# A change to a kernel

A Trainium2 kernel in raw Bass. Each change is traced through the code before it is run; then its result is given, and at the end why.

## The inputs

From the reference program:

~~~python
D_MODEL = 1024
BATCH = 1
SEQ = 256
DEPTH = 1
HEAD_DIM = 64
ROT_DIM = HEAD_DIM // 4
ROPE_THETA = 500000.0
NORM_EPS = 1e-6
NEG_INF = -1e30
BIG = 1e30
A_HEADS = 8
A_BLOCK = 256
A_TOPK = 3
A_QBLOCK = 64
B_HEADS = 8
B_KV_HEADS = 2
B_GROUP = B_HEADS // B_KV_HEADS
CMP_LEN = 32
CMP_STRIDE = 16
CMP_HIDDEN = 256
SLC_BLOCK = 64
SLC_TOPN = 16
WINDOW = 512
B_QBLOCK = 64
PEER_HEADS = 8
PEER_NKEYS = 128
PEER_N = PEER_NKEYS * PEER_NKEYS
PEER_QDIM = 256
PEER_HALF = PEER_QDIM // 2
PEER_TOPK = 16
PEER_CHUNK = 128
A_WIDTH = A_HEADS * HEAD_DIM
B_WIDTH = B_HEADS * HEAD_DIM
B_KV_WIDTH = B_KV_HEADS * HEAD_DIM
N_BRANCH = 2
IN_COLS = 3 * A_WIDTH + B_WIDTH + 6 * B_KV_WIDTH + 3 * B_HEADS + N_BRANCH * D_MODEL
DEPTH_2 = 2
N_MIXERS = 2
N_ATTN_LAYERS = (DEPTH_2 + 1) // 2
N_POOL_LAYERS = DEPTH_2 // 2
GRID_W = 64
EPS = 1e-6
N_HEADS = D_MODEL // HEAD_DIM
N_KV_HEADS = 4
GQA_GROUP = N_HEADS // N_KV_HEADS
Q_BLOCK = 128
ROPE_THETA_2 = 10000.0
ROPE_PAIRS = HEAD_DIM // 4
def setup_inputs(seed=0):
    out = dict(first_inputs(seed))
    for name, value in second_inputs(seed + 1).items():
        if name != "x":
            out[name + "_2"] = value
    return out
def setup_inputs(seed=0):
    import zlib
    import numpy as np
    out = dict(_drawn_inputs(seed))
    spreads = {}
    factors = {'b_merge': 2.994,
     'a_q_g': 4.592,
     'a_k_g': 3.921,
     'b_q_g': 3.898,
     'b_kc_g': 6.066,
     'b_ks_g': 5.519,
     'b_kw_g': 5.397,
     'cmp_pos_k': 4.72,
     'cmp_k_b1': 8.0,
     'cmp_k_b2': 8.0,
     'cmp_v_b1': 5.614,
     'cmp_v_b2': 3.386,
     'attn_norm_2': 4.946,
     'attn_q_gain_2': 8.0,
     'attn_k_gain_2': 7.574,
     'xattn_norm_2': 7.773,
     'mem_norm_2': 5.405,
     'ffn_conv_b_2': 3.004}
    for name, (base, spread) in spreads.items():
        noise = np.random.default_rng([zlib.crc32(name.encode()), seed]).standard_normal(out[name].shape)
        drawn = base * np.exp(spread * noise) if base else spread * noise
        out[name] = __import__('jax').numpy.asarray(drawn.astype(out[name].dtype))
    for name, factor in factors.items():
        out[name] = (out[name] * factor).astype(out[name].dtype)
    return out
~~~

## The kernel

This version passes the check below. Parts that the changes do not touch are left out, as marked.

~~~python
from contextlib import ExitStack
import numpy as np
import concourse.bass as bass
from concourse import mybir
F32 = mybir.dt.float32
F32R = mybir.dt.float32r
U32 = mybir.dt.uint32
BF16 = mybir.dt.bfloat16
ALU = mybir.AluOpType
ACT = mybir.ActivationFunctionType
AXX = mybir.AxisListType.X
P = 128
S = 256
T = S // P
D = 1024
KD = D // P
HD = 64
# ... lines 18 to 20 left out
A_HEADS = B_HEADS = 8
KV_HEADS = 2
# ... lines 23 to 28 left out
N_CMP = (S - CMP_LEN) // CMP_STRIDE + 1
# ... lines 30 to 65 left out
UNITS = weight_units()
UNIT = {name: n for n, name in enumerate(UNITS)}
# ... lines 68 to 71 left out
FIRST2 = UNIT[("xk", 1, 0)]
PRELOAD = 48
# ... lines 74 to 79 stand in the diff
    out = [(("win", n, t), "da"[t]) for n in range(N_WIN) for t in range(T)]
    out += [(("mg", 0), "a")] + [(("win2", kv), "d") for kv in range(2)]
    out += [(("mg", g), "a") for g in range(1, 4)]
# ... lines 83 to 92 stand in the diff
    out += [(("xk", 0, g), "a") for g in range(4)] + [(("ua", e), "a") for e in range(BEFORE - 1)]
# ... lines 94 to 109 left out
GROUPS = bank_groups()
GROUP = {name: q for q, (name, _) in enumerate(GROUPS)}
# ... lines 112 to 114 left out
    return who, sum(1 for _, w in GROUPS[:q + 1] if w == who)
# ... lines 116 to 118 left out
GAINS_OF = TURNS + ["pool"]
BY_FACTORS = ("norm1", "norm2", "ffn1")
FIRST_TURN = {0: (0, 0), 1: (1, 0), 2: (2, 0), 6: (2, 1), 3: (3, 0), 7: (3, 1), 4: (6, 0), 5: (7, 0)}
FIRST_SIGNALS = {0: 1, 1: 2, 2: 3, 6: 3, 3: 4, 7: 4, 4: 5, 5: 6}
IN_HALVES = 2
SPREAD = ("norm2", "ffn1")
# ... lines 125 to 128 left out
    def __init__(self, at=0):
        self.at = at
    def take(self, n):
        self.at += n
        return slice(self.at - n, self.at)
SM = Columns()
IDENT, EPSC, GAINS, IOTA = SM.take(P), SM.take(1), SM.take(len(GAINS_OF) * KD), SM.take(NKEYS)
SMALL1 = IOTA.start
CONV, BMERGE, PKEYS = SM.take(DEPTH2 * 2 * NF * 4), SM.take(2 * KD), SM.take(2 * NKEYS)
ROPE1, ROPE2 = SM.take(2 * T * 8), SM.take(2 * T * 2 * 16)
HG1, HC1, HG2 = SM.take(5 * ROT), SM.take(5), SM.take(2 * HD)
# ... lines 140 to 145 stand in the diff
            return ctx.enter_context(nc.sbuf_tensor(name, shape, dt))
        def sem(name):
            return ctx.enter_context(nc.semaphore(name))
        smalls = sb("smalls", [P, SM.at])
        stat = sb("stat", [P, 11])
        att = sb("att", [P, 3, 4, T])
        HT_room = sb("HT", [P, 2 * KD * S + 128], F32R)
# ... lines 153 to 169 left out
        HT = HT_at("norm1")
        ident = smalls[:, IDENT]
        iota = smalls[:, IOTA]
        eps = smalls[:, EPSC]
# ... lines 174 to 180 left out
        def area(t, cols, *dims, dt=None):
            v = t[:, cols.take(int(np.prod(dims)))]
            if dt is not None:
                v = v.bitcast(dt)
            names = " ".join(f"d{i}" for i in range(len(dims)))
            sizes = {f"d{i}": d for i, d in enumerate(dims)}
            return v.rearrange(f"p ({names}) -> p {names}", **sizes) if len(dims) > 1 else v
# ... lines 188 to 193 left out
        mgate = tensor(layer, "mgate", KD, 2, S)
# ... lines 195 to 198 left out
        inner = ExitStack()
# ... lines 200 to 206 stand in the diff
        blocksT = tensor(inner, "blocksT", 2, 2, 16, 2, N_CMP, dt=F32R)
        attn1 = tensor(inner, "attn1", 20 * S + 2048 + L1.at + 2000)
# ... lines 209 to 232 stand in the diff
        inner = ExitStack()
# ... lines 234 to 238 left out
        cmask = consts1[:, CMASK].rearrange("p (t n) -> p t n", t=T)
        cany = consts1[:, CANY]
        cpos = consts1[:, CPOS].rearrange("p (v k) -> p v k", v=2)
        cb1 = consts1[:, CB1].rearrange("p (v n) -> p v n", v=2)
# ... lines 243 to 248 stand in the diff
        memN = tensor(choice, "memN", T, D)
# ... lines 250 to 351 left out
        w_lo_win, ropeg1_made, qcol_made = sem("w_lo_win_by_vector"), sem("rope_gains_of_layer1"), sem("query_gains_made")
# ... lines 353 to 362 left out
        bank_full = sem("bank_full")
        bank_freed = {"a": sem("bank_freed_by_scalar"), "d": sem("bank_freed_by_vector")}
# ... lines 365 to 372 left out
        last_gate_made = sem("last_gate_made")
        gate3_done, blocks_done, merged_done = sem("gate3_done"), sem("blocks_done"), sem("merged_done")
# ... lines 375 to 381 stand in the diff
        hot_by_d, hot_by_p, hot_by_a = sem("hot_by_vector"), sem("hot_by_pool"), sem("hot_by_scalar")
# ... lines 383 to 394 left out
# ... lines 395 to 407 stand in the diff
                eng.wait_ge(bank_freed[who], count)
        def wait_wide(eng, name):
            eng.wait_ge(wide_out, 4 * (WIDE.index(name) + 1))
        def wait_wide_done(eng, name, t, h):
            eng.wait_ge(wide_done, 4 * WIDE.index(name) + 2 * t + h + 1)
# ... lines 413 to 468 left out
        def tok(t):
            return slice(t * P, (t + 1) * P)
# ... lines 471 to 523 left out
        def turned_bank(use, j):
            return PS[2 + j % 2] if use == "ab" else bank(("pt2", j % 2))
        def outputs_to(use, j):
            return (0 if use == "ab" else 8) + sum(job["last"] for job in USES[use][0][:j - JOBS[use] + 1])
        def flat(ap):
            return ap.rearrange("p a b -> p (a b)")
# ... lines 530 to 655 left out
        def _(pe):
            state = {"frees": 0}
            def mm(out, lhsT, rhs, start, stop, **kw):
                ins = pe.matmul(out, lhsT, rhs, start=start, stop=stop, **kw)
                if state["frees"]:
                    ins.then_inc(w_freed, 1)
                    state["frees"] = 0
                return ins
            def mm3(out, left, right, start, stop, **kw):
                for n, (a, b) in enumerate(((0, 0), (0, 1), (1, 0))):
                    ins = mm(out, left(a), right(b), start and n == 0, stop and n == 2, **kw)
                return ins
            def weights_of(*name):
                u = UNIT[name]
                pe.wait_ge(*lo_made(u))
                state["frees"] = u not in (0, FIRST2)
                return lambda part: wsplit[:, u % NSPLIT, part, :]
            def tiles_of(w, **sizes):
                return lambda part: w(part).rearrange("p (k n) -> p k n", **sizes)
            def open_bank(name):
                q = GROUP[name]
                if q >= RING:
                    wait_freed(pe, GROUPS[q - RING][0])
                return PS[4 + q % RING]
# ... lines 680 to 719 left out
            def feature_tile(out, unit, src, fresh=None):
                w = tiles_of(weights_of(*unit), k=KD)
                for k in range(KD):
                    wait_turned(fresh, k)
                    ins = mm3(out, lambda a: w(a)[:, k, :], lambda b: src[:, b, k, :], k == 0, k == KD - 1)
                return ins
# ... lines 726 to 757 left out
            def wide(name, unit, src, kt, ready, k0=0):
# ... lines 759 to 776 left out
                for h in range(2):
                    products(kt - 1, last, 0, h).then_inc(wide_done, 1)
                for h in range(2):
                    products(kt - 2, w, 1, h)
# ... lines 781 to 795 stand in the diff
                for step in range(n + 3):
                    if step < n:
                        job, j = jobs[step], j0 + step
# ... lines 799 to 814 left out
                    if step >= 3:
# ... lines 816 to 818 left out
                        for d in range(len(job["dest"])):
# ... lines 820 to 832 stand in the diff
# ... lines 833 to 836 left out
                w = tiles_of(weights_of("up", f), k=8)
# ... lines 838 to 840 left out
            def begin_up(f):
                wait_freed(pe, ("ya", 3))
                b = open_bank(("up", f))
                w = tiles_of(weights_of("up", f), k=8)
                if f:
                    state["frees"] = 0
                up_products(b, w, 0)
                begun.append((b, w))
# ... lines 849 to 860 left out
            def values_of_memory(n, qs):
                for q in qs:
                    w = tiles_of(weights_of("xv1", n, q), k=2)
                    for t in range(T):
# ... lines 865 to 869 left out
                        if q == 3:
                            ins.then_inc(xvb_full if n else bank_full, 1)
            def attention_by_pairs(use):
                jobs, _, Pb, Tb = USES[use]
# ... lines 874 to 879 stand in the diff
                        pe.wait_ge(s_exp, j - 2)
                    for t in range(T):
                        w = seen(use, t)
                        for i in range(2):
                            job = jobs[2 * p + i]
                            ins = mm(pair_bank(use, j + i)[:, t * S:t * S + w], job["q"](t), job["k"][:, 0:w], True, True)
                            if t == T - 1:
                                ins.then_inc(s_full, 1)
                def turn_probs(p):
                    for i in range(2):
# ... lines 890 to 893 left out
                        for kt, t, at in turned_blocks(use):
                            ins = pe.transpose(turned_bank(use, j)[:, at:at + P], Pb[:, j % 4, t, kt * P:(kt + 1) * P], ident)
# ... lines 896 to 935 stand in the diff
# ... lines 936 to 949 left out
            def merge_gates(gs):
                for g in gs:
                    b = open_bank(("mg", g))
                    for c in range(2):
                        ins = feature_tile(b[:, c * S:(c + 1) * S], ("mg", 2 * g + c), HT)
                    ins.then_inc(bank_full, 1)
# ... lines 956 to 971 left out
                    w = tiles_of(weights_of("cmp", kv, q), k=4)
# ... lines 973 to 979 left out
            for kv in range(2):
# ... lines 981 to 985 left out
                ins.then_inc(bank_full, 1)
            merge_gates([5])
# ... lines 988 to 1029 stand in the diff
                if f < len(begun):
# ... lines 1031 to 1034 left out
                up_products(b, w, 1).then_inc(bank_full, 1)
# ... lines 1036 to 1254 left out
        def _(act):
# ... lines 1256 to 1267 left out
            def full(name):
                split_to(units_to(name) + 3)
                wait_full(act, name)
# ... lines 1271 to 1327 left out
            def copy_bank(name, dst, width=512, rows=P, scale=1.0):
                full(name)
                src = bank(name)[0:rows, 0:width]
                if len(dst.shape) == 3:
                    src = src.rearrange("p (a b) -> p a b", a=dst.shape[1])
                act.activation(dst, src, ACT.Copy, scale=scale).then_inc(bank_freed["a"], 1)
# ... lines 1334 to 1340 left out
            def attention(use):
                jobs, _, Pb, Tb = USES[use]
                j0, n = JOBS[use], len(jobs)
                for step in range(n + 2):
# ... lines 1345 to 1353 left out
                    if step >= 2:
                        j = j0 + step - 2
                        act.wait_ge(t_full, j + 1)
                        if step >= 4:
                            act.wait_ge(y_full, j - 1)
                        act.activation(flat(Tb[:, j % 2, :, :]), PS[2 + j % 2][:, :], ACT.Copy).then_inc(t_out, 1)
            def attention_by_pairs(use):
                jobs, Sb, Pb, Tb = USES[use]
                j0, n = JOBS[use], len(jobs) // 2
                n_out = P * len(turned_blocks(use))
                for step in range(n + 2):
                    if step < n:
                        for i in range(2):
                            j = j0 + 2 * step + i
                            act.wait_ge(s_max, j + 1)
                            if step >= 2:
                                act.wait_ge(t_full, j - 3)
                            for t in range(T):
                                w = seen(use, t)
                                src = Sb[step % 2][:, i, t, 0:w] if Sb is not None else pair_bank(use, j)[:, t * S:(t + 1) * S]
                                scale = -1.0 if Sb is not None else jobs[2 * step + i]["scale"][:, t:t + 1]
# ... lines 1375 to 1397 stand in the diff
                    if (use, step) == ("self", n):
                        split_to(WO_SPLIT + 3)
                    if step >= 2 and jobs[2 * (step - 2) + 1]["last"]:
# ... lines 1401 to 1406 stand in the diff
            first_norm_out()
            for n in range(N_WIN):
# ... lines 1409 to 1411 left out
                ins.then_inc(bank_freed["a"], 1)
# ... lines 1413 to 1418 left out
            def merge_gates(gs):
                for g in gs:
                    full(("mg", g))
                    for c in range(2):
                        n = 2 * g + c
                        ins = act.activation(mgate[:, n % KD, n // KD, :], bank(("mg", g))[:, c * S:(c + 1) * S],
                                             ACT.Sigmoid, bias=smalls[:, BMERGE][:, n:n + 1])
                    ins.then_inc(bank_freed["a"], 1)
            merge_gates(range(4))
            split_to(units_to(("hid", 1)) + 3)
            for kv in range(2):
                wait_freed(act, ("hid", kv))
                act.activation(hid[0:2 * N_CMP, kv, :], hid[0:2 * N_CMP, kv, :], ACT.Gelu_apprx_tanh).then_inc(cmp_gelu, 1)
            merge_gates([4])
            merge_gates([5])
# ... lines 1434 to 1459 stand in the diff
            norm_sums("mem", memN, Hp, lambda t: act.wait_ge(in_mem, 16))
            split_to(units_to(("out",)) + 2)
# ... lines 1462 to 1654 left out
        def _(dve):
            links, split, limit = [0], [0], [CHOICE]
            def split_to(u1):
                for u in range(split[0], min(u1, limit[0])):
                    if u % 2 == 0 or u < WIN_END or CMP0 <= u < CMP_END or OUT0 <= u < CHOICE or ALONE <= u < ALONE_END:
                        dve.wait_ge(w_hi, u + 1)
                        dve.tensor_tensor(wsplit[:, u % NSPLIT, 1, :], sb_raw(u), f32(wsplit[:, u % NSPLIT, 0, :]),
                                          ALU.subtract).then_inc(lo_made(u)[0], 1)
                    split[0] = u + 1
            def full(name):
                split_to(units_to(name) + 3)
                wait_full(dve, name)
            def link(ins):
                ins.then_inc(chain, 1)
                links[0] += 1
                dve.wait_ge(chain, links[0])
# ... lines 1671 to 1716 left out
            def copy_bank(name, dst, src):
                full(name)
                dve.tensor_copy(dst, src).then_inc(bank_freed["d"], 1)
# ... lines 1720 to 1791 left out
            def key_block(n):
# ... lines 1793 to 1799 left out
                link(dve.tensor_tensor(hv, hv, st[2].unsqueeze(3).to_broadcast([P, T, N_KV, HD]), ALU.mult))
                for t in range(T):
# ... lines 1802 to 1817 stand in the diff
# ... lines 1818 to 1840 left out
            def attention_by_pairs(use):
# ... lines 1842 to 1884 left out
                def low_part(p):
                    job = jobs[2 * p]
                    dve.wait_ge(y_hi, outputs_to(use, j0 + 2 * p + 1))
                    dve.tensor_tensor(job["dest"][:, 1, :], bank(job["y"])[:, 0:S], f32(job["dest"][:, 0, :]),
# ... lines 1889 to 1902 stand in the diff
                    if (use, step) == ("self", n):
# ... lines 1904 to 1909 stand in the diff
# ... lines 1910 to 1921 left out
            for kv in range(2):
# ... lines 1923 to 1929 left out
                ins.then_inc(bank_freed["d"], 1)
# ... lines 1931 to 1933 left out
            for kv in range(2):
                full(("hid", kv))
                dve.tensor_tensor(hid[0:2 * N_CMP, kv, :], bank(("hid", kv))[0:2 * N_CMP, 0:CMP_HID],
# ... lines 1937 to 1949 stand in the diff
            split_to(units_to(("mg", 6)) + 3)
            dve.wait_ge(cmp_root, 1)
            link(dve.reciprocal(cst[w, 2, :], cst[w, 1, :]))
            link(dve.tensor_tensor(kvc[w, 0, :, :], kvc[w, 0, :, :], cst[w, 2, :].unsqueeze(2).to_broadcast([N_CMP, 2, HD]),
# ... lines 1954 to 1982 stand in the diff
                wait_freed(dve, ("up", f))
# ... lines 1984 to 2184 left out
                            dve.tensor_tensor(o, o, bank(("py", t, g2))[:, :], ALU.add).then_inc(pool_done, 1)
# ... lines 2186 to 2239 left out
    full = np.zeros((w.shape[0], n), np.float32)
# ... lines 2241 to 2244 left out
    at = np.cumsum([0, 512, 512, 512, 512, 128, 128, 128, 128, 128, 128, 24])
# ... lines 2246 to 2279 left out
def on_all(v):
    return np.broadcast_to(v.reshape(1, -1), (P, v.size))
# ... lines 2282 to 2294 left out
    cmask = np.where(seen, 0.0, NEG).reshape(T, P, N_CMP).transpose(1, 0, 2)
# ... lines 2296 to 2303 left out
    flat = lambda v: np.asarray(v, np.float32).reshape(P, -1)
# ... lines 2305 to 2308 left out
def lay_out(a):
    rope1, rope2, causal, cmask, some, band = tables()
# ... lines 2311 to 2317 left out
    small = np.concatenate(
# ... lines 2319 to 2321 left out
        + [on_all(a[n][0][:ROT]) for n in HEADS1] + [by_partition(np.tile(unrotated(a[n][0]), 2)) for n in HEADS1]
        + [on_all(a[n][0]) for n in ("attn_q_gain_2", "attn_k_gain_2")], axis=1)
    layer1 = np.concatenate(
# ... lines 2325 to 2331 stand in the diff
        "weights": np.stack([units[name] for name in UNITS]),
# ... lines 2333 to 2337 left out
def kernel(**inputs):
# ... lines 2339 to 2342 left out
    for name, v in lay_out({k: np.asarray(v) for k, v in inputs.items()}).items():
        arrays[name] = np.ascontiguousarray(v)
        args.append(nc.dram_tensor(name, v.shape, F32, kind="ExternalInput").ap())
    args.append(nc.dram_tensor("result", (1, S, D), F32, kind="ExternalOutput").ap())
# ... lines 2347 to 2349 left out
~~~

## The check

Each version is built for the chip and then run in the instruction-level simulator with its race detector on. The run must end, and the outputs must be finite and agree with the reference within bounds. A version can fail by a data race, a semaphore race, a deadlock, NaN or inf, wrong values, a read of memory that it has not written, or a refusal by the build. The simulator fills memory that was never written with NaN and refuses most reads of bytes that still belong to an earlier tile.

## Change 1, to the kernel above

~~~diff
--- before.py
+++ after.py
@@ -74,6 +74,9 @@
 ALONE, ALONE_END = FIRST2, len(UNITS)
 EARLY, BEFORE = 16, 8
 V_RING = 16
+QK_ORDER = (0, 4, 1, 5, 2, 3, 6)
+CMP_ROWS = B_HEADS * N_CMP
+TURNED_SLOTS = {"ab": 4, "self": 2}
 def queries_behind(hp):
     return range(2 * hp + 3, min(2 * hp + 5, PEER_HEADS))
 def bank_groups():
@@ -83,10 +86,12 @@
     out += [(("hid", kv), "d") for kv in range(2)] + [(("mg", 4), "a")]
     out += [(("hidT", kv), "d") for kv in range(2)] + [(("mg", 5), "a")]
     out += [(("c2", kv), "d") for kv in range(2)] + [(("mg", 6), "a")]
-    out += [(("qkt", m), "ad"[m % 2]) for m in range(7)] + [(("mg", 7), "m"), (("kcT",), "d")]
-    out += [(("scmp", g), "d") for g in range(KV_HEADS)] + [(("ya", p), "d") for p in range(4)]
-    out += [(("pct", m), "a") for m in range(4)] + [(("yb", r), "d") for r in range(4)]
-    out += [(("up", f), "d") for f in range(KD)]
+    out += [(("qkt", m), "ad"[n % 2]) for n, m in enumerate(QK_ORDER)]
+    out += [(("mg", 7), "m"), (("kcT",), "d"), (("scmp",), "d"), (("pct",), "a")]
+    out += [(("held", 0), "m")] + [(("ya", p), "d") for p in range(3)]
+    out += [(("held", 1), "m"), (("ya", 3), "d")] + [(("yb", r), "d") for r in range(2)]
+    out += [(("held", 2), "m")] + [(("yb", r), "d") for r in range(2, 4)] + [(("up", 0), "d"), (("held", 3), "m")]
+    out += [(("up", f), "d") for f in range(1, KD)]
     out += [(("pq", g), "a") for g in range(3)]
     for hp in range(4):
         out += [(("sc", m), "a") for m in (2 * hp, 2 * hp + 1)] + [(("pq", g), "a") for g in queries_behind(hp)]
@@ -140,6 +145,7 @@
 L1 = Columns()
 MASK, CMASK, CANY, CPOS = L1.take(T * S), L1.take(T * N_CMP), L1.take(T), L1.take(2 * 16)
 CB1, CB2, CW2, KCG = L1.take(2 * CMP_HID), L1.take(2 * HD), L1.take(2 * 2 * HD), L1.take(HD)
+OWN_ROWS, OWN_HALF = L1.take(B_HEADS), L1.take(KV_HEADS)
 def block_stack(nc: bass.Bass, x, mem, weights, expert_u, expert_v, small, layer1, band, wide_gains, out):
     with ExitStack() as ctx:
         def sb(name, shape, dt=F32):
@@ -200,7 +206,7 @@
         projq = tensor(inner, "projq", T, NORMED)
         c = Columns()
         projq_flat = projq[:, :, :].rearrange("p t n -> p (t n)")
-        Pr, PT = area(projq_flat, c, 4, T, S), area(projq_flat, c, 2, T, S)
+        Pr, PT = area(projq_flat, c, 4, T, S), area(projq_flat, c, 4, 3, P)
         scores = ExitStack()
         masked_too = tensor(scores, "masked_scores", 2, T, S)
         scores.close()
@@ -209,24 +215,27 @@
         c = Columns()
         qkT, SMx = area(attn1, c, 14, S), [area(attn1, c, 2, T, S), masked_too]
         sq1 = attn1[:, 0:2 * T * 512].rearrange("p (b t n) -> p b t n", b=2, t=T)
-        pcT = area(attn1, c, B_HEADS, S)
+        pcT = area(attn1, c, S)
         c.at = 20 * S
         rtmp1 = area(attn1, c, 2, T, 8, ROT)
         c.at = 20 * S
         blocks = area(attn1, c, 2, 16, 2, N_CMP)
         ropeg1 = area(attn1, c, 2, 5, T, ROT)
         qcol = area(attn1, c, 2)
+        vown = area(attn1, c, B_HEADS, HD)
+        assert c.at <= 20 * S + 2048
         c.at = 20 * S + 2048
         consts1 = area(attn1, c, L1.at)
         gate3 = area(attn1, c, T, 3 * B_HEADS)
         hstat1 = area(attn1, c, 3, T, N_NORMED)
         hid = area(attn1, c, 2, CMP_HID)
-        hidT = area(attn1, c, 2, 2, 2 * N_CMP)
+        hidT, hid_all = area(attn1, c, 2, 2 * N_CMP), area(attn1, c, 2, 4, 2 * N_CMP)
         kvc = area(attn1, c, 2, KV_HEADS, HD)
         ctmp = area(attn1, c, 2, KV_HEADS, HD)
         cst = area(attn1, c, 3, KV_HEADS)
-        kcT = area(attn1, c, 16)
-        scmp = area(attn1, c, 16, 16)
+        kcT = area(attn1, c, KV_HEADS, N_CMP)
+        vcmp = area(attn1, c, HD)
+        scmp = area(attn1, c, T, CMP_ROWS)
         cred = area(attn1, c, 3, 16)
         assert c.at <= 20 * S + 2048 + L1.at + 2000
         inner.close()
@@ -243,6 +252,7 @@
         cb2 = consts1[:, CB2].rearrange("p (v n) -> p v n", v=2)
         cw2 = consts1[:, CW2].rearrange("p (v k n) -> p v k n", v=2, k=2)
         kcg = consts1[:, KCG]
+        own_rows, own_half = consts1[:, OWN_ROWS], consts1[:, OWN_HALF]
         choice = ExitStack()
         Hp = tensor(choice, "Hp", T, D)
         kout = tensor(choice, "kout", KD, S)
@@ -375,7 +385,7 @@
         cmp_gelu, cmp_sum, cmp_root = sem("cmp_gelu"), sem("cmp_sum"), sem("cmp_root")
         cmp_key, cmp_less, cmp_exp, cmp_prob = sem("cmp_key"), sem("cmp_less"), sem("cmp_exp"), sem("cmp_prob")
         s_full, s_max, s_exp, s_prob = sem("scores_full"), sem("scores_max"), sem("scores_exp"), sem("scores_prob")
-        last_gate_full, last_gate_out = sem("last_gate_full"), sem("last_gate_out")
+        last_gate_full, cmp_value = sem("last_gate_full"), sem("cmp_value")
         xvb_full, xvb_out = sem("memory_values_full"), [sem("memory_values_out_by_scalar"), sem("memory_values_out_by_vector")]
         t_full, t_out, y_full = sem("probsT_full"), sem("probsT_out"), sem("y_full")
         gate_less, gate_exp, ex_done = sem("gate_less"), sem("gate_exp"), sem("experts_done")
@@ -395,13 +405,13 @@
         def bank(name):
             return PS[4 + GROUP[name] % RING]
         def wait_full(eng, name):
-            eng.wait_ge(bank_full, sum(1 for n, _ in GROUPS[:GROUP[name] + 1] if n[0] not in ("ya", "yb", "y2", "pt2", "yx", "xvb") and n != ("mg", 7)))
+            eng.wait_ge(bank_full, sum(1 for n, _ in GROUPS[:GROUP[name] + 1] if n[0] not in ("ya", "yb", "y2", "pt2", "yx", "xvb", "held") and n != ("mg", 7)))
         def wait_freed(eng, name):
             who, count = freed(GROUP[name])
             if who == "x":
                 eng.wait_ge(xvb_out[name[1]], 1)
             elif who == "m":
-                eng.wait_ge(last_gate_out, 1)
+                eng.wait_ge(last_gate_made, 4)
             elif who == "t":
                 eng.wait_ge(t_out, JOBS["self"] + 2 * (name[1] + 1))
             else:
@@ -781,15 +791,34 @@
                     if h == 1:
                         state["frees"] = frees
                     products(kt - 1, last, 1, h).then_inc(wide_done, 1)
+            def turn_heads(ms):
+                for m in ms:
+                    b = open_bank(("qkt", m))
+                    for s in range(2):
+                        for t in range(T):
+                            ins = pe.transpose(b[:, s * S + t * P:s * S + (t + 1) * P],
+                                               projq[:, t, (2 * m + s) * P:(2 * m + s + 1) * P], ident)
+                    ins.then_inc(bank_full, 1)
+            def compressed_keys():
+                b = open_bank(("kcT",))
+                pe.wait_ge(cmp_key, 1)
+                mm(b[:, 0:N_CMP], flat(kvc[0:N_CMP, 0, :, :]), ident[0:N_CMP, 0:N_CMP], True, True).then_inc(bank_full, 1)
+            def compressed_scores():
+                wait_freed(pe, ("qkt", 2))
+                wait_freed(pe, ("qkt", 3))
+                wait_freed(pe, ("kcT",))
+                b = open_bank(("scmp",))
+                for t in range(T):
+                    for r in range(4):
+                        at = (4 * t + r) * KV_HEADS * N_CMP
+                        ins = mm(b[:, at:at + KV_HEADS * N_CMP], qkT[:, 4 + r, tok(t)], flat(kcT[:, :, :]), True, True)
+                ins.then_inc(bank_full, 1)
             def turn_compressed():
                 pe.wait_ge(cmp_prob, 1)
-                for m in range(4):
-                    b = open_bank(("pct", m))
-                    for s in range(2):
-                        for t in range(T):
-                            ins = pe.transpose(b[0:N_CMP, s * S + t * P:s * S + (t + 1) * P],
-                                               scmp[:, (2 * m + s) * T + t, 0:N_CMP], ident)
-                    ins.then_inc(bank_full, 1)
+                b = open_bank(("pct",))
+                for t in range(T):
+                    ins = pe.transpose(b[0:CMP_ROWS, tok(t)], scmp[:, t, :], ident)
+                ins.then_inc(bank_full, 1)
             def attention(use):
                 jobs, _, Pb, Tb = USES[use]
                 j0, n = JOBS[use], len(jobs)
@@ -820,13 +849,19 @@
                             for kt in range(T):
                                 ins = mm(b[:, d * S:(d + 1) * S], job["v"](kt)[d], Tb[:, j % 2, kt, :], kt == 0, kt == T - 1)
                         ins.then_inc(y_full, 1)
-            def last_gate(c):
-                ins = feature_tile(bank(("mg", 7))[:, c * S:(c + 1) * S], ("mg", 14 + c), HT)
-                if c == 1:
+            last_units = []
+            def last_gates(n0, n1):
+                for n in range(n0, n1):
+                    c, k = divmod(n, KD)
+                    if n == 0:
+                        open_bank(("mg", 7))
+                    if k == 0:
+                        last_units.append(tiles_of(weights_of("mg", 14 + c), k=KD))
+                    w = last_units[c]
+                    ins = mm3(bank(("mg", 7))[:, c * S:(c + 1) * S], lambda a: w(a)[:, k, :], lambda b: HT[:, b, k, :],
+                              k == 0, k == KD - 1)
+                if n1 == 2 * KD:
                     ins.then_inc(last_gate_full, 1)
-            def last_gate_half(w, half):
-                for k in range(4 * half, 4 * half + 4):
-                    mm3(bank(("mg", 7))[:, 0:S], lambda a: w(a)[:, k, :], lambda b: HT[:, b, k, :], k == 0, k == KD - 1)
             def up_products(b, w, br):
                 for k in range(4):
                     ins = mm3(b[:, br * S:(br + 1) * S], lambda a: w(a)[:, 4 * br + k, :],
@@ -874,6 +909,11 @@
                 j0, n = JOBS[use], len(jobs) // 2
                 def scores(p):
                     j = j0 + 2 * p
+                    if use == "ab" and p in (0, 2):
+                        wait_freed(pe, ("qkt", p // 2))
+                        wait_freed(pe, ("qkt", 4 + p // 2))
+                    if (use, p) == ("ab", A_HEADS // 2):
+                        wait_freed(pe, ("qkt", 6))
                     if use == "ab" and p >= 1:
                         pe.wait_ge(s_max, j)
                     if use == "self" and p >= 2:
@@ -896,40 +936,58 @@
                         ins.then_inc(t_full, 1)
                 def values(p):
                     pair, j = jobs[2 * p:2 * p + 2], j0 + 2 * p
-                    if (use, p) == ("ab", A_HEADS // 2):
-                        turn_compressed()
                     b = open_bank(pair[0]["y"]) if pair[0]["first"] else bank(pair[0]["y"])
-                    for job in pair:
-                        if job["cmp"] is not None:
-                            g, h = job["cmp"]
-                            wait_freed(pe, ("pct", h // 2))
-                            mm(b[job["rows"], 0:S], kvc[0:N_CMP, 1, g, :], pcT[0:N_CMP, h, :], True, False)
+                    if pair[0]["cmp"] is not None:
+                        r = pair[0]["cmp"][1]
+                        wait_freed(pe, ("pct",))
+                        pe.wait_ge(cmp_value, 1)
+                        mm(b[:, 0:S], flat(vown[0:CMP_ROWS, 2 * r:2 * r + 2, :]), pcT[0:CMP_ROWS, :], True, False)
                     pe.wait_ge(t_out, j + 2)
                     products = value_products(use, pair[0])
                     for kt, at, width, to, start, stop in products:
                         for i, job in enumerate(pair):
                             first = job["first"] and job["cmp"] is None
                             last = job["y"][0] != "yb" or job["cmp"] is None
-                            ins = mm(b[job["rows"], to:to + width], job["v"](kt), flat(Tb[:, (j + i) % 2, :, :])[:, at:at + width],
+                            ins = mm(b[job["rows"], to:to + width], job["v"](kt), flat(Tb[:, (j + i) % TURNED_SLOTS[use], :, :])[:, at:at + width],
                                      first and start, last and stop)
                             if (kt, at) == products[-1][:2]:
                                 ins.then_inc(y_full, 1)
-                scores(0)
+                if use == "ab":
+                    turn_heads(QK_ORDER[0:4])
+                    scores(0)
+                    turn_heads(QK_ORDER[4:7])
+                    compressed_keys()
+                    scores(1)
+                    last_gates(0, 2)
+                else:
+                    scores(0)
                 for step in range(n + 2):
                     if (use, step) == ("self", 1):
                         values_of_memory(1, [3])
-                    if (use, step) == ("ab", 1):
-                        last_gate(1)
-                    if step + 1 < n:
+                    if step + 1 < n and (use, step) != ("ab", 0):
                         scores(step + 1)
-                    if step >= n and use == "ab":
-                        begin_up(step - n)
+                    if (use, step) == ("ab", 2):
+                        last_gates(2, 5)
+                    if (use, step) == ("ab", 4):
+                        last_gates(5, 8)
+                    if (use, step) == ("ab", n - 1):
+                        last_gates(9, 10)
                     if step >= n and use == "self":
                         begin_wo(step - n)
                     if 1 <= step <= n:
                         turn_probs(step - 1)
+                    if (use, step) == ("ab", 1):
+                        compressed_scores()
+                    if (use, step) == ("ab", 4):
+                        turn_compressed()
+                        last_gates(8, 9)
+                    if (use, step) == ("ab", n + 1):
+                        last_gates(10, 16)
+                        begin_up(0)
                     if step >= 2:
                         values(step - 2)
+                if use == "ab":
+                    begin_up(1)
             def turn_first(b):
                 pe.wait_ge(warm_made, 1)
                 for _ in range(10):
@@ -988,42 +1046,15 @@
             for kv in range(2):
                 b = open_bank(("c2", kv))
                 wait_freed(pe, ("hidT", kv))
-                for g in range(KV_HEADS):
+                for g in range(KV_HEADS if kv == 0 else 0):
                     for k in range(2):
-                        ins = mm(b[0:N_CMP, g * HD:(g + 1) * HD], hidT[:, kv, k, g * N_CMP:(g + 1) * N_CMP],
+                        ins = mm(b[0:N_CMP, g * HD:(g + 1) * HD], hidT[:, k, g * N_CMP:(g + 1) * N_CMP],
                                  cw2[:, kv, k, :], k == 0, k == 1)
+                for k in range(2 if kv == 1 else 0):
+                    ins = mm(b[0:CMP_ROWS, 0:HD], flat(hid_all[:, k, :, :]), cw2[:, kv, k, :], k == 0, k == 1)
                 ins.then_inc(bank_full, 1)
             merge_gates([6])
             pe.wait_ge(head_done, 4)
-            for m in range(7):
-                b = open_bank(("qkt", m))
-                for s in range(2):
-                    for t in range(T):
-                        ins = pe.transpose(b[:, s * S + t * P:s * S + (t + 1) * P],
-                                           projq[:, t, (2 * m + s) * P:(2 * m + s + 1) * P], ident)
-                ins.then_inc(bank_full, 1)
-            b = open_bank(("kcT",))
-            pe.wait_ge(cmp_key, 1)
-            for g in range(KV_HEADS):
-                ins = mm(b[HD * g:HD * g + HD, 0:N_CMP], kvc[0:N_CMP, 0, g, :], ident[0:N_CMP, 0:N_CMP], True, True)
-            ins.then_inc(bank_full, 1)
-            open_bank(("mg", 7))
-            w = tiles_of(weights_of("mg", 14), k=KD)
-            last_gate_half(w, 0)
-            wait_freed(pe, ("qkt", 2))
-            wait_freed(pe, ("qkt", 3))
-            wait_freed(pe, ("kcT",))
-            banks = [open_bank(("scmp", g)) for g in range(KV_HEADS)]
-            for r in range(4):
-                for t in range(T):
-                    for g in range(KV_HEADS):
-                        ins = mm(banks[g][:, (2 * r + t) * 16:(2 * r + t) * 16 + N_CMP], qkT[HD * g:HD * g + HD, 4 + r, tok(t)],
-                                 kcT[HD * g:HD * g + HD, 0:N_CMP], True, True)
-                        if (r, t) == (3, T - 1):
-                            ins.then_inc(bank_full, 1)
-            last_gate_half(w, 1)
-            wait_freed(pe, ("qkt", 5))
-            wait_freed(pe, ("qkt", 6))
             attention_by_pairs("ab")
             wait_freed(pe, ("yb", 3))
             for f in range(KD):
@@ -1375,23 +1406,25 @@
                                 ins = act.activation(Pb[:, j % 4, t, 0:w], src, ACT.Exp, bias=att[:, 0, j % 4, t:t + 1],
                                                      scale=scale, accum_out=att[:, 1, j % 4, t:t + 1])
                             ins.then_inc(s_exp, 1)
-                    if (use, step) == ("ab", 1):
-                        act.wait_ge(last_gate_full, 1)
-                        act.activation(mgate[:, 6:8, 1, :], bank(("mg", 7))[:, :].rearrange("p (c n) -> p c n", c=2),
-                                       ACT.Copy).then_inc(last_gate_out, 1)
-                    if (use, step - 2) == ("ab", A_HEADS // 2):
-                        for m in range(4):
-                            copy_bank(("pct", m), pcT[0:N_CMP, 2 * m:2 * m + 2, :], rows=N_CMP)
+                    if (use, step) == ("ab", 0):
+                        last_heads_out()
+                        split_to(units_to(("mg", 7)) + 2)
+                    if (use, step) == ("ab", 4):
+                        copy_bank(("pct",), pcT[0:CMP_ROWS, :], width=S, rows=CMP_ROWS)
                     if (use, step) == ("self", n):
                         split_to(WO_SPLIT + 2)
                     if 1 <= step <= n:
                         for i in range(2):
                             j = j0 + 2 * (step - 1) + i
                             act.wait_ge(t_full, j + 1)
-                            if step >= 2:
-                                act.wait_ge(y_full, j - 1)
-                            act.activation(flat(Tb[:, j % 2, :, :])[:, 0:n_out], turned_bank(use, j)[:, 0:n_out],
+                            slots = TURNED_SLOTS[use]
+                            if 2 * (step - 1) >= slots:
+                                act.wait_ge(y_full, j - slots + 1)
+                            act.activation(flat(Tb[:, j % slots, :, :])[:, 0:n_out], turned_bank(use, j)[:, 0:n_out],
                                            ACT.Copy).then_inc(t_out, 1)
+                    if (use, step) == ("ab", 1):
+                        act.wait_ge(cmp_less, 1)
+                        act.activation(scmp, scmp, ACT.Exp).then_inc(cmp_exp, 1)
                     if (use, step) == ("self", 1):
                         act.wait_ge(xvb_full, 1)
                         act.activation(H2[:, 0, 512:1024], bank(("xvb", 0))[:, :], ACT.Copy).then_inc(xvb_out[0], 1)
@@ -1401,6 +1434,8 @@
                         job, j = jobs[2 * (step - 2)], j0 + 2 * (step - 2)
                         act.wait_ge(y_full, j + 2)
                         act.activation(job["dest"][:, 0, :], bank(job["y"])[:, 0:S], ACT.Copy).then_inc(y_hi, 1)
+                    if (use, step) == ("ab", n - 1):
+                        split_to(UNIT["up", 0] + 3)
             act.dma_start(smalls[:, 0:SMALL1], small[:, 0:SMALL1]).then_inc(in_small, 16)
             act.wait_ge(warm_made, 1)
             norm_sums("norm1", X1, H1, lambda t: act.wait_ge(in_x[t], 16))
@@ -1434,26 +1469,28 @@
             split_to(units_to(("mg", 6)))
             act.wait_ge(cmp_sum, 1)
             act.activation(cst[0:N_CMP, 1, :], cst[0:N_CMP, 0, :], ACT.Sqrt, bias=eps[0:N_CMP], scale=1.0 / HD).then_inc(cmp_root, 1)
-            merge_gates([6])
-            split_to(units_to(("mg", 7)) + 1)
             hc1 = smalls[:, HC1]
             act.activation(qcol, hc1[:, 0:2], ACT.Copy, scale=HD ** -0.5).then_inc(qcol_made, 1)
+            act.activation(att[:, 1, 3, 1:2], eps, ACT.Exp)
+            copy_bank(("mg", 6), mgate[:, 4:6, 1, :])
+            split_to(units_to(("mg", 7)) + 1)
             act.wait_ge(qcol_made, 1)
-            for m in range(0, 6, 2):
-                copy_bank(("qkt", m), qkT[:, 2 * m:2 * m + 2, :], scale=qcol[:, m // 2:m // 2 + 1] if m < 4 else hc1[:, 2:3])
-            full(("qkt", 6))
-            for j in range(2):
-                ins = act.activation(qkT[:, 12 + j, :], bank(("qkt", 6))[:, j * S:(j + 1) * S], ACT.Copy, scale=hc1[:, 3 + j:4 + j])
-            ins.then_inc(bank_freed["a"], 1)
-            act.wait_ge(cmp_less, 1)
-            act.activation(scmp[:, :, 0:N_CMP], scmp[:, :, 0:N_CMP], ACT.Exp).then_inc(cmp_exp, 1)
-            split_to(units_to(("mg", 7)) + 2)
+            for m in QK_ORDER[0:6:2]:
+                copy_bank(("qkt", m), qkT[:, 2 * m:2 * m + 2, :], scale=qcol[:, m // 2:m // 2 + 1])
+            def last_heads_out():
+                full(("qkt", 6))
+                for j in range(2):
+                    ins = act.activation(qkT[:, 12 + j, :], bank(("qkt", 6))[:, j * S:(j + 1) * S], ACT.Copy,
+                                         scale=hc1[:, 3 + j:4 + j])
+                ins.then_inc(bank_freed["a"], 1)
             attention_by_pairs("ab")
             act.dma_start(memN[:, :, :], mem.rearrange(tokens_first, p=P)).then_inc(in_mem, 16)
             split_to(UNIT["up", 0] + 3)
-            wait_freed(act, ("mg", 7))
-            for n in (14, 15):
-                act.activation(mgate[:, n % KD, 1, :], mgate[:, n % KD, 1, :], ACT.Sigmoid,
+            for n in range(12, 16):
+                if n == 14:
+                    act.wait_ge(last_gate_full, 1)
+                src = mgate[:, n % KD, 1, :] if n < 14 else bank(("mg", 7))[:, (n - 14) * S:(n - 13) * S]
+                act.activation(mgate[:, n % KD, 1, :], src, ACT.Sigmoid,
                                bias=smalls[:, BMERGE][:, n:n + 1]).then_inc(last_gate_made, 1)
             split_to(UNIT["out", 6])
             act.wait_ge(merged_done, KD)
@@ -1802,16 +1839,40 @@
                     ins = rotate_axial(hv, t, slice(0, N_KV), 1, 4 + n + 1)
                 ins.then_inc(head_done, 1)
             w = slice(0, N_CMP)
-            sc3 = scmp[:, :, w]
+            sc3 = scmp.rearrange("p t (h n) -> p (t h) n", n=N_CMP)
+            def last_queries_out():
+                full(("qkt", 3))
+                dve.tensor_scalar(qkT[:, 6:8, :], bank(("qkt", 3))[:, :].rearrange("p (a b) -> p a b", a=2),
+                                  qcol[:, 1:2], None, ALU.mult).then_inc(bank_freed["d"], 1)
+            def compressed_keys_out():
+                full(("kcT",))
+                dve.tensor_tensor(kcT, bank(("kcT",))[:, 0:N_CMP].unsqueeze(1).to_broadcast([P, KV_HEADS, N_CMP]),
+                                  own_half.unsqueeze(2).to_broadcast([P, KV_HEADS, N_CMP]), ALU.mult).then_inc(bank_freed["d"], 1)
+            def compressed_less():
+                full(("scmp",))
+                for t in range(T):
+                    ins = dve.tensor_tensor(scmp[:, t, :].rearrange("p (h n) -> p h n", n=N_CMP),
+                                            bank(("scmp",))[:, t * CMP_ROWS:(t + 1) * CMP_ROWS].rearrange("p (h n) -> p h n", n=N_CMP),
+                                            cmask[:, t, :].unsqueeze(1).to_broadcast([P, B_HEADS, N_CMP]), ALU.add)
+                ins.then_inc(bank_freed["d"], 1)
+                wait_freed(dve, ("scmp",))
+                link(dve.tensor_reduce(cred[:, 0, :], sc3, AXX, ALU.max))
+                dve.tensor_tensor(sc3, sc3, cred[:, 0, :].unsqueeze(2).to_broadcast([P, 16, N_CMP]), ALU.subtract)\
+                   .then_inc(cmp_less, 1)
             def compressed_softmax():
                 dve.wait_ge(cmp_exp, 1)
                 link(dve.tensor_reduce(cred[:, 1, :], sc3, AXX, ALU.add))
                 link(dve.reciprocal(cred[:, 2, :], cred[:, 1, :]))
-                r2 = cred[:, 2, :].rearrange("p (h t) -> p h t", t=T)
-                link(dve.tensor_tensor(r2, r2, cany.unsqueeze(1).to_broadcast([P, 8, T]), ALU.mult))
+                r2 = cred[:, 2, :].rearrange("p (t h) -> p t h", t=T)
+                link(dve.tensor_tensor(r2, r2, cany.unsqueeze(2).to_broadcast([P, T, B_HEADS]), ALU.mult))
                 dve.wait_ge(gate3_done, 1)
-                link(dve.tensor_tensor(r2, r2, gate3.rearrange("p t (h b) -> p h t b", b=3)[:, :, :, 0], ALU.mult))
+                r2 = cred[:, 2, :].rearrange("p (t r g) -> p t r g", t=T, r=4)
+                link(dve.tensor_tensor(r2, r2, gate3.rearrange("p t (g r b) -> p t r g b", g=KV_HEADS, b=3)[:, :, :, :, 0], ALU.mult))
                 dve.tensor_tensor(sc3, sc3, cred[:, 2, :].unsqueeze(2).to_broadcast([P, 16, N_CMP]), ALU.mult).then_inc(cmp_prob, 1)
+            def own_values():
+                dve.tensor_tensor(vown[0:CMP_ROWS, :, :], vcmp[0:CMP_ROWS, :].unsqueeze(1).to_broadcast([CMP_ROWS, B_HEADS, HD]),
+                                  own_rows[0:CMP_ROWS].unsqueeze(2).to_broadcast([CMP_ROWS, B_HEADS, HD]),
+                                  ALU.mult).then_inc(cmp_value, 1)
             def attention(use):
                 jobs, _, Pb, Tb = USES[use]
                 j0, n = JOBS[use], len(jobs)
@@ -1889,14 +1950,22 @@
                                       ALU.subtract).then_inc(bank_freed["d"], 1)
                 maxima = masked_maxima if use == "ab" else scaled_maxima
                 maxima(0)
+                if use == "ab":
+                    last_queries_out()
                 maxima(1)
+                if use == "ab":
+                    compressed_keys_out()
                 for step in range(n + 2):
                     if step < n:
                         normalise(step)
+                    if step + 2 < n:
+                        maxima(step + 2)
+                    if (use, step) == ("ab", 0):
+                        compressed_less()
                     if (use, step) == ("ab", 1):
                         compressed_softmax()
-                    if step + 2 < n:
-                        maxima(step + 2)
+                    if (use, step) == ("ab", n):
+                        split_to(UNIT["up", 0] + 3)
                     if (use, step) == ("self", 1):
                         dve.wait_ge(xvb_full, 2)
                         dve.tensor_copy(H2[:, 1, 512:1024], bank(("xvb", 1))[:, :]).then_inc(xvb_out[1], 1)
@@ -1904,6 +1973,8 @@
                         split_to(WO_SPLIT + 3)
                     if step >= 2 and jobs[2 * (step - 2) + 1]["last"]:
                         low_part(step - 2)
+                    if (use, step) == ("ab", 2):
+                        own_values()
                     if (use, step) == ("self", n - 1):
                         split_to(WO_SPLIT + 2)
             dve.wait_ge(in_small, 16)
@@ -1937,13 +2008,18 @@
                                   cb1[0:2 * N_CMP, kv, :], ALU.add).then_inc(bank_freed["d"], 1)
             split_to(units_to(("mg", 4)) + 3)
             for kv in range(2):
-                copy_bank(("hidT", kv), hidT[:, kv, :, :],
-                          bank(("hidT", kv))[:, 0:64].rearrange("p (k n) -> p k n", k=2)[:, :, 0:2 * N_CMP])
+                src = bank(("hidT", kv))[:, 0:64].rearrange("p (k n) -> p k n", k=2)[:, :, 0:2 * N_CMP]
+                if kv == 0:
+                    copy_bank(("hidT", 0), hidT, src)
+                else:
+                    copy_bank(("hidT", 1), hid_all, src.unsqueeze(2).to_broadcast([P, 2, 4, 2 * N_CMP]))
             split_to(units_to(("mg", 5)) + 3)
-            for kv in range(2):
-                full(("c2", kv))
-                dve.tensor_tensor(kvc[w, kv, :, :], bank(("c2", kv))[w, 0:2 * HD].rearrange("p (g d) -> p g d", g=2),
-                                  cb2[w, kv, :].unsqueeze(1).to_broadcast([N_CMP, 2, HD]), ALU.add).then_inc(bank_freed["d"], 1)
+            full(("c2", 0))
+            dve.tensor_tensor(kvc[w, 0, :, :], bank(("c2", 0))[w, 0:2 * HD].rearrange("p (g d) -> p g d", g=2),
+                              cb2[w, 0, :].unsqueeze(1).to_broadcast([N_CMP, 2, HD]), ALU.add).then_inc(bank_freed["d"], 1)
+            full(("c2", 1))
+            dve.tensor_tensor(vcmp[0:CMP_ROWS, :], bank(("c2", 1))[0:CMP_ROWS, 0:HD], cb2[0:CMP_ROWS, 1, :],
+                              ALU.add).then_inc(bank_freed["d"], 1)
             wait_freed(dve, ("c2", 0))
             link(dve.tensor_tensor(ctmp[w, 0, :, :], kvc[w, 0, :, :], kvc[w, 0, :, :], ALU.mult))
             dve.tensor_reduce(cst[w, 0, :], ctmp[w, 0, :, :], AXX, ALU.add).then_inc(cmp_sum, 1)
@@ -1954,29 +2030,17 @@
                                    ALU.mult))
             dve.tensor_tensor(kvc[w, 0, :, :], kvc[w, 0, :, :], kcg[w].unsqueeze(1).to_broadcast([N_CMP, 2, HD]),
                               ALU.mult).then_inc(cmp_key, 1)
-            dve.wait_ge(qcol_made, 1)
-            for m in range(1, 6, 2):
+            for m in (4, 5):
                 full(("qkt", m))
                 dve.tensor_scalar(qkT[:, 2 * m:2 * m + 2, :], bank(("qkt", m))[:, :].rearrange("p (a b) -> p a b", a=2),
-                                  qcol[:, m // 2:m // 2 + 1] if m < 4 else smalls[:, HC1][:, 2:3], None,
-                                  ALU.mult).then_inc(bank_freed["d"], 1)
-            copy_bank(("kcT",), kcT[:, 0:N_CMP], bank(("kcT",))[:, 0:N_CMP])
+                                  smalls[:, HC1][:, 2:3], None, ALU.mult).then_inc(bank_freed["d"], 1)
             split_to(units_to(("mg", 7)) + 2)
-            sc4 = scmp[:, :, :].rearrange("p (h t) n -> p h t n", t=T)[:, :, :, w]
-            for g in range(KV_HEADS):
-                full(("scmp", g))
-                src = bank(("scmp", g))[:, 0:4 * T * 16].rearrange("p (r t n) -> p r t n", r=4, t=T)[:, :, :, w]
-                dve.tensor_tensor(sc4[:, 4 * g:4 * g + 4], src, cmask.unsqueeze(1).to_broadcast([P, 4, T, N_CMP]),
-                                  ALU.add).then_inc(bank_freed["d"], 1)
-            wait_freed(dve, ("scmp", 1))
-            link(dve.tensor_reduce(cred[:, 0, :], sc3, AXX, ALU.max))
-            dve.tensor_tensor(sc3, sc3, cred[:, 0, :].unsqueeze(2).to_broadcast([P, 16, N_CMP]), ALU.subtract)\
-               .then_inc(cmp_less, 1)
+            dve.wait_ge(qcol_made, 1)
             attention_by_pairs("ab")
             for f in range(KD):
                 full(("up", f))
-                if f >= 6:
-                    dve.wait_ge(last_gate_made, f - 5)
+                if f >= 4:
+                    dve.wait_ge(last_gate_made, f - 3)
                 tmp = uptmp[:, f % 2, :, :]
                 dve.tensor_tensor(tmp, bank(("up", f))[:, :].rearrange("p (b n) -> p b n", b=2), mgate[:, f, :, :],
                                   ALU.mult).then_inc(bank_freed["d"], 1)
@@ -2325,7 +2389,8 @@
         [causal, cmask, some] + [a[n][0].reshape(16, P).T for n in ("cmp_pos_k", "cmp_pos_v")]
         + [on_all(a[n][0]) for n in ("cmp_k_b1", "cmp_v_b1", "cmp_k_b2", "cmp_v_b2")]
         + [a[n][0].reshape(2, P, HD).transpose(1, 0, 2).reshape(P, -1) for n in ("cmp_k_w2", "cmp_v_w2")]
-        + [on_all(a["b_kc_g"][0])], axis=1)
+        + [on_all(a["b_kc_g"][0])]
+        + [(np.arange(P)[:, None] // n == np.arange(m)).astype(np.float32) for n, m in ((N_CMP, B_HEADS), (HD, KV_HEADS))], axis=1)
     assert small.shape[1] == SM.at and layer1.shape[1] == L1.at
     return {
         "x": a["x"], "mem": a["mem_2"],
~~~

### Trace

**1. The diff, hunk by hunk.**
- Constants: `QK_ORDER`, `CMP_ROWS` = 8·15 = 120, `TURNED_SLOTS`.
- `bank_groups`: new `qkt` order, single `scmp` and `pct`, and four `held` entries owned by "m".
- `L1`: `OWN_ROWS` and `OWN_HALF`, ten more columns, filled in `lay_out`.
- `projq` overlay: `PT` becomes [4,3,P] after `Pr` [4,T,S].
- `attn1`: `pcT` shrinks to S; `vown`, `hid_all`, `vcmp` are new; `kcT` and `scmp` change shape.
- Semaphores: `cmp_value` replaces `last_gate_out`; "m" now waits for `last_gate_made` ≥ 4.
- TensorE: `qkt` transposes, compressed keys and scores, and gate products move inside `attention_by_pairs("ab")`.
- ScalarE: `last_heads_out`, the compressed exp, `pct`, and sigmoids 12 to 15 move.
- VectorE: `last_queries_out`, `compressed_keys_out`, `compressed_less`, `own_values` move or are new.

**2. Bank ring.** Do the `held` entries keep the `("mg", 7)` bank free of other users? Counting from `qkt 0` = 0 with four ring banks, mg7 is 7, kcT 8, scmp 9, pct 10, held0 11, ya0–2 12–14, held1 15, ya3 16, yb0–1 17–18, held2 19, yb2–3 20–21, up0 22, held3 23, up1–3 24–26, up4 27. Entries 7, 11, 15, 19, 23 and 27 share a residue. Only up4 opens that bank again, and `open_bank` then waits through held3 for `last_gate_made` ≥ 4. ScalarE gives the last two of those four after `act.wait_ge(last_gate_full, 1)`. The ring holds if its length is four; that line is left out.

**3. Free counts.** ScalarE frees in the order mg6, qkt 0, 1, 2, 6, pct; the list gives "a" to the same names in that order. VectorE frees qkt 4, 5, 3, kcT, scmp, matching "d". The two sequences agree with `freed`.

**4. First scores.** Are heads read before they exist? `scores(0)` waits for qkt 0 and 4, `scores(2)` for qkt 1 and 5, and p = 4 for qkt 6. Queries qkt 2 and 3 are waited for in `compressed_scores` at step 1, while `scores(4)` comes at step 3. These reads are covered.

**5. Compressed algebra.** Rows of `pcT` are (2r+g)·15+n, from `at = (4 * t + r) * KV_HEADS * N_CMP`. `hid_all` repeats 30 columns four times, so the `vcmp` row r·30+g·15+n matches. `own_rows` is p//15 == m, so `vown[..., 2r:2r+2, :]` yields both halves of pair r. The gate view `(g r b) -> r g` agrees with `r2`. That the first job of a pair is group 0 is in left-out lines.

**6. Space in `attn1`.** Columns 20S onward: 960 + 320 + 2 + 512 = 1794 ≤ 2048. After `consts1`: 48+512+60+240+256+256+6+30+64+240+48 = 1760, plus `hstat1`; with 28 normalised heads that is 168, giving 1928 ≤ 2000. Both asserts hold on that count.

**7. Mgate columns 4:6.** ScalarE writes them raw from mg6 and reads them in place later with no direct wait. TensorE waits for qkt 0 on the same `bank_freed["a"]` count, which includes mg6's increment, and ScalarE later waits for `t_full`. The chain orders them.

**8. The `projq` overlay.** `projq_flat` is t·NORMED + n. Fourteen blocks of 128 give NORMED = 1792, so `projq` has 3584 columns, and `Pr` (2048) plus `PT` (1536) fill them exactly. `Pr` slot j is flat 512j to 512j+511. Head block m at t = 0 is flat 256m to 256m+255. So `Pr` slot 1 lies over blocks m = 2 and m = 3 of token tile 0.

The removed code transposed all seven blocks and then ran `wait_freed(pe, ("qkt", 5))` and `wait_freed(pe, ("qkt", 6))` before any score. Now TensorE runs `turn_heads(QK_ORDER[0:4])`, `scores(0)`, then `turn_heads(QK_ORDER[4:7])`, which reads blocks 2, 3 and 6.

**9. Can ScalarE overwrite block 3 before its transpose?** At step 0, i = 1, j = 1, ScalarE runs `act.activation(Pb[:, j % 4, t, 0:w], ...)`. For t = 1 and w = 256 this writes flat 768 to 1023, exactly the input of block m = 3 at t = 0.

What ScalarE has waited for by then: its copies of qkt 0, 1 and 2, whose `full` reaches qkt 2's `bank_full` only, then `s_max` ≥ 2. The qkt 3 transposes are issued after qkt 2's last increment and signal with the next one.

What stands behind `s_max` ≥ 2: VectorE runs `maxima(0)` before `last_queries_out()`, so it has seen qkt 4, qkt 5 and the `s_full` of `scores(0)`. `scores(0)` precedes the second `turn_heads` on TensorE, so its signal says nothing of later reads. The `t_full` wait applies only for `step >= 2`. No printed wait links the qkt 3 transposes to this exp.

**10. Do other overlays have the same gap?** Slot 0 covers blocks 0 and 1, whose copies ScalarE made itself. Block 2 is covered by `full(("qkt", 2))`. Slot 3 covers block 6 at t = 0, written at step 1; `last_heads_out()` at step 0 waits for qkt 6, and thereby qkt 3, but only after the step 0 exps. `PT` is written after `t_full`, behind all seven blocks. Only block 3 against slot 1 is open.

**11. Could timing hide it?** Usually the transposes would finish while VectorE computes maxima, so the values may be right. Engines are independent processors ordered only by semaphores, as the Trainium skill's architecture page states; likely timing is no order, and the detector looks for one. The body of `masked_maxima` is left out; by its name and inputs it has no reason to wait for qkt 3. `USES`, which ties `Pb` to `Pr`, is also left out, though the four-slot indexing fits.

**12. Hang check.** Gate chunks open mg7 behind qkt 5, and `weights_of` is called once per unit at n = 0 and 8. `cmp_less` is given before ScalarE's step 1 wait, and `cmp_prob` before `turn_compressed` at step 4. `units_to` is left out, so the split lookahead cannot be settled; no cycle appears in the printed lines.

**13. Weighing.** The arithmetic, bank ring and new sums hold. The one open access is ScalarE's exp into `Pr` slot 1 over `projq` block 3 while TensorE may still read it. The forecast is a data race, met early in the attention; the left-out maxima code is the main doubt.

Verdict before the run: it fails with a data race (chance of passing: 24 in 100).

### Result

The version failed with a data race.

~~~text
RaceCondition: Single-core race (core 0)
WRITE(projq) without proper synchronization with prior op READ(projq) which is PE instruction #802, but this WRITE is only synchronized with PE instructions through #801.
Prior Instruction I-1615 :  PE Matmult wait:S[bank_freed_by_vector]>=15 out=[dt.float32@bank4_set:[[512, 128], [1, 128]]] in=[dt.float32@smalls_set:[[1334, 128], [1, 128]], dt.float32@projq_set+768:[[3584, 128], [1, 128]]] start_tensor_calc=True stop_tensor_calc=True is_transpose=True tile_size=(128, 128) tile_position=(0, 0) 
Current Instruction I-9345 : ACT Activation out=[dt.float32@projq_set+768:[[3584, 128], [1, 256]], dt.float32@att_set+11:[[24, 128], [1, 1]]] in=[dt.float32@attn1_set+4352:[[10714, 128], [1, 256]], dt.float32@att_set+3:[[24, 128], [1, 1]], -1, 0] func=ActivationFunctionType.Exp  update:S[scores_exp]++1
~~~

## Trying a fix

Steps 8 and 9 found it. The READ at projq +768 is the PE transpose of block 3, whose bank_freed_by_vector>=15 is its open_bank; the WRITE is ScalarE's step 0 exp for j = 1, t = 1, ordered only through PE #801. ScalarE lacks a wait for qkt 3's bank_full.

~~~diff
--- before.py
+++ after.py
@@ -1484,4 +1484,5 @@
                                          scale=hc1[:, 3 + j:4 + j])
                 ins.then_inc(bank_freed["a"], 1)
+            wait_full(act, ("qkt", 3))
             attention_by_pairs("ab")
             act.dma_start(memN[:, :, :], mem.rearrange(tokens_first, p=P)).then_inc(in_mem, 16)
~~~

The count of qkt 3 comes from its last transpose, so every read of block 3 precedes the exps into slot 1. TensorE reaches it after banks 0 and 4 are freed, both released before either engine's attention, so no cycle arises. Later slots lie behind `last_heads_out()`. No semaphore count or space changes. The remaining risk is a second fault that this one hid, in overlays, weight splitting or the late gate products. Chance of passing: 72 in 100.

The patched version passed the check.

The run confirms that the added `wait_full(act, ("qkt", 3))` orders the accesses, and that no further fault was hidden from this check; the patched version was not run on a chip. It cures the fault and leaves the change standing. It orders slightly more than the race needs: the step 0 exps of j = 0, whose slot lies over blocks 0 and 1, and the t = 0 exp of j = 1, which lies over block 2, now wait for qkt 3 as well. The printed code shows no second place to mend.

## Why change 1 failed

The deciding rule comes from the Trainium skill's architecture page: engines run in parallel, and unsynchronised access to the same memory is a real hazard. A wait on one signal of TensorE covers only what TensorE did before that signal, and `scores(0)` now signals before the last three blocks are turned. Before the change, ScalarE ran `full(("qkt", 6))` ahead of all attention, which covered every block. A chip could overwrite a head before its transpose; timing may often hide this (not run).

The trace in hindsight. The forecast was right, and step 9 decided it. Step 8's "before any score" holds only for the attention scores, since the removed code ran the compressed scores ahead of its waits for qkt 5 and 6. Step 1 lists sigmoids 12 to 15 as moved, but only 12 and 13 change place; 14 and 15 stood after the attention before the change too. It also lists the gate products as moving inside the attention, where `last_gate(1)` already stood. Step 9's picture of `s_max` rested on the left-out `masked_maxima`, and step 11 named that and the left-out `USES`; the message settles both for this access. Its row lengths also bear out 3584 columns for `projq` and the total of `attn1`: 5120 + 2048 + 1546 + 2000 = 10714. Step 2's ring length of four and step 12's unseen `units_to` were left open; the pass of the patched version is consistent with both.

To carry over. When attention is started earlier over a buffer that reuses its inputs' bytes, map each output slot to the input blocks beneath it and check that the write is ordered, directly or through other waits, after the last read of each block, not merely after scores issued before that read.
